# A change to a kernel

A Trainium2 kernel in raw Bass for eight cores. Each change is traced through the code before it is run; then its result is given, and at the end why.

## The inputs

From the reference program:

~~~python
D_MODEL = 1024
BATCH = 8
SEQ = 2048
DEPTH = 1
DEC_BATCH = 128
DEC_SEQ = 1
D_MIX = D_MODEL
C_CONV = D_MIX // 2
CONV_WIDTH = 31
DN_HEADS = 4
DN_DK = (D_MIX - C_CONV) // DN_HEADS
DN_DV = DN_DK
DN_QK = DN_HEADS * DN_DK
DN_V = DN_HEADS * DN_DV
QKV_COLS = 2 * DN_QK + DN_V
SHORT_CONV = 4
DN_CHUNK = 64
N_MEM = 256
MEM_HEADS = 4
MEM_HD = D_MODEL // MEM_HEADS
D_FF = -(-8 * D_MODEL // (3 * 256)) * 256
O_GLU_A = 0
O_GLU_B = C_CONV
O_QKV = 2 * C_CONV
O_Z = O_QKV + QKV_COLS
O_BETA = O_Z + DN_V
O_DECAY = O_BETA + DN_HEADS
IN_COLS = O_DECAY + DN_HEADS
def setup_inputs(seed: int = 0) -> dict:
    key = jax.random.key(seed)
    ks = jax.random.split(key, 32)
    def nrm(k, shape, scale):
        return jax.random.normal(k, shape, jnp.float32) * scale
    def gain(k, shape):
        return 1.0 + 0.05 * jax.random.normal(k, shape, jnp.float32)
    dt = jnp.exp(jax.random.uniform(ks[10], (DEPTH, DN_HEADS), jnp.float32, math.log(1e-3), math.log(1e-1)))
    return {
        'x_prompt': nrm(ks[0], (BATCH, SEQ, D_MODEL), 1.0),
        'x_sample': nrm(ks[1], (DEC_BATCH, DEC_SEQ, D_MODEL), 1.0),
        'mem_prompt': nrm(ks[2], (BATCH, N_MEM, D_MODEL), 1.0),
        'cache_conv': nrm(ks[3], (DEPTH, DEC_BATCH, CONV_WIDTH - 1, C_CONV), 0.5),
        'state_short_conv': nrm(ks[4], (DEPTH, DEC_BATCH, SHORT_CONV - 1, QKV_COLS), 1.0),
        'state_delta': nrm(ks[5], (DEPTH, DEC_BATCH, DN_HEADS, DN_DK, DN_DV), 0.1),
        'cache_mem_k': nrm(ks[6], (DEPTH, DEC_BATCH, N_MEM, MEM_HEADS, MEM_HD), 1.0),
        'cache_mem_v': nrm(ks[7], (DEPTH, DEC_BATCH, N_MEM, MEM_HEADS, MEM_HD), 1.0),
        'norm_mix': gain(ks[8], (DEPTH, D_MODEL)),
        'w_in': nrm(ks[9], (DEPTH, D_MODEL, IN_COLS), D_MODEL ** -0.5),
        'conv_w': nrm(ks[11], (DEPTH, CONV_WIDTH, C_CONV), CONV_WIDTH ** -0.5),
        'conv_b': nrm(ks[12], (DEPTH, C_CONV), 0.02),
        'conv_ln_g': gain(ks[13], (DEPTH, C_CONV)),
        'conv_ln_b': nrm(ks[14], (DEPTH, C_CONV), 0.02),
        'sc_w': nrm(ks[15], (DEPTH, SHORT_CONV, QKV_COLS), SHORT_CONV ** -0.5),
        'a_log': jnp.log(jax.random.uniform(ks[16], (DEPTH, DN_HEADS), jnp.float32, 1.0, 16.0)),
        'dt_bias': dt + jnp.log(-jnp.expm1(-dt)),
        'dn_norm': gain(ks[17], (DEPTH, DN_DV)),
        'w_out': nrm(ks[18], (DEPTH, D_MIX, D_MODEL), D_MIX ** -0.5),
        'norm_mem_q': gain(ks[19], (DEPTH, D_MODEL)),
        'norm_mem_kv': gain(ks[20], (DEPTH, D_MODEL)),
        'w_mq': nrm(ks[21], (DEPTH, D_MODEL, MEM_HEADS * MEM_HD), D_MODEL ** -0.5),
        'w_mk': nrm(ks[22], (DEPTH, D_MODEL, MEM_HEADS * MEM_HD), D_MODEL ** -0.5),
        'w_mv': nrm(ks[23], (DEPTH, D_MODEL, MEM_HEADS * MEM_HD), D_MODEL ** -0.5),
        'w_mo': nrm(ks[24], (DEPTH, MEM_HEADS * MEM_HD, D_MODEL), (MEM_HEADS * MEM_HD) ** -0.5),
        'norm_ffn': gain(ks[25], (DEPTH, D_MODEL)),
        'w_gate': nrm(ks[26], (DEPTH, D_MODEL, D_FF), D_MODEL ** -0.5),
        'w_up': nrm(ks[27], (DEPTH, D_MODEL, D_FF), D_MODEL ** -0.5),
        'w_down': nrm(ks[28], (DEPTH, D_FF, D_MODEL), D_FF ** -0.5),
        'norm_f': gain(ks[29], (D_MODEL,)),
    }
~~~

## The kernel

This version passes the check below. Parts that the changes do not touch are left out, as marked.

~~~python
import numpy as np
import concourse.bass as bass
import concourse.mybir as mybir
from contextlib import ExitStack
from concourse.bass_utils import run_bass_kernel_spmd
F32 = mybir.dt.float32
BF16 = mybir.dt.bfloat16
AF = mybir.ActivationFunctionType
ALU = mybir.AluOpType
AX = mybir.AxisListType
T = 2048
NS = 16
TT = T + NS
NT = 16
D = 1024
# ... lines 16 to 38 left out
NCST = C_ID32 + 32
PC_CONVW, PC_CONVB, PC_LNG, PC_LNB, PC_SCW, PC_DN, PC_ALOG, PC_DTB, PC_W4 = 0, 124, 128, 132, 136, 184, 185, 186, 187
NPC = PC_W4 + 128
PR_GMIX, PR_GMQ, PR_GFFN, PR_GKV, PR_GF, PR_DN4, PR_ALOG, PR_DTB = 0, 1024, 2048, 3072, 4096, 5120, 5632, 5636
NPR = 5640
def make_params(inp):
    pc = np.zeros((128, NPC), np.float32)
    pc[:, PC_CONVW:PC_CONVW + 124] = inp["conv_w"][0].reshape(31, 4, 128).transpose(2, 1, 0).reshape(128, 124)
    pc[:, PC_CONVB:PC_CONVB + 4] = inp["conv_b"][0].reshape(4, 128).T
    pc[:, PC_LNG:PC_LNG + 4] = inp["conv_ln_g"][0].reshape(4, 128).T
    pc[:, PC_LNB:PC_LNB + 4] = inp["conv_ln_b"][0].reshape(4, 128).T
    pc[:, PC_SCW:PC_SCW + 48] = inp["sc_w"][0].reshape(4, 12, 128).transpose(2, 1, 0).reshape(128, 48)
    pc[:, PC_DN] = inp["dn_norm"][0]
    w32 = np.concatenate([inp["conv_w"][0], np.zeros((1, 512), np.float32)])
    pc[:, PC_W4:PC_W4 + 128] = w32.reshape(8, 4, 16, 32).transpose(1, 3, 2, 0).reshape(128, 128)
    pc[:4, PC_ALOG] = inp["a_log"][0]
    pc[:4, PC_DTB] = inp["dt_bias"][0]
    pr = np.zeros((128, NPR), np.float32)
    bc = lambda v: np.broadcast_to(np.asarray(v, np.float32).reshape(1, -1), (128, np.asarray(v).size))
    pr[:, PR_GMIX:PR_GMIX + 1024] = bc(inp["norm_mix"][0])
    pr[:, PR_GMQ:PR_GMQ + 1024] = bc(inp["norm_mem_q"][0])
    pr[:, PR_GFFN:PR_GFFN + 1024] = bc(inp["norm_ffn"][0])
    pr[:, PR_GKV:PR_GKV + 1024] = bc(inp["norm_mem_kv"][0])
    pr[:, PR_GF:PR_GF + 1024] = bc(inp["norm_f"])
    pr[:, PR_DN4:PR_DN4 + 512] = bc(np.tile(inp["dn_norm"][0], 4))
    pr[:, PR_ALOG:PR_ALOG + 4] = bc(inp["a_log"][0])
# ... lines 65 to 71 stand in the diff
class Counts:
    def __init__(self, table):
        self.table = table
        self.now = {}
        self.at = {}
    def up(self, name, by, step):
        self.now[name] = self.now.get(name, 0) + by
        self.at[(name,) + step] = self.now[name]
        return by
# ... lines 81 to 91 left out
    def wait_ge(self, name, value):
        if self.seen.get(name, 0) < value:
            self.seen[name] = value
            self.e.wait_ge(self.sems[name], value)
# ... lines 96 to 102 left out
    def t(self, shape, dt, name):
        nb = 2 if dt == BF16 else 4
        for s in shape[1:]:
            nb *= s
        nb = (nb + 63) // 64 * 64
        assert self.off + nb <= self.top, ("SBUF overflow", name, self.off, nb, self.top)
        self.n += 1
        h = self.nc.alloc_sbuf_tensor_at("%s_%s%d" % (name, self.tag, self.n), list(shape), dt, offset=self.off)
        self.off += nb
        return h
def build_nc():
    first = Counts(None)
    names = ["%s_%s" % (e, s) for e in ("pe", "act", "dve", "pool") for s in STAGES]
    program(bass.Bass("TRN2", target_bir_lowering=False), first, names + list(LOADS) + list(STORES) + ["bar"])
# ... lines 117 to 119 left out
def program(nc, C, names):
    def dr(name, shape, out=False):
        return nc.dram_tensor(name, list(shape), F32, kind="ExternalOutput" if out else "ExternalInput").ap()
    x_p = dr("x_p", [T, D]); x_s = dr("x_s", [NS, D]); mem = dr("mem", [256, D])
    cconv = dr("cconv", [NS * 30, 512]); ssc = dr("ssc", [NS * 3, 1536]); sdel = dr("sdel", [NS * 4, 128, 128])
    cmk = dr("cmk", [NS, 256, 1024]); cmv = dr("cmv", [NS, 256, 1024])
    w_in = dr("w_in", [D, 3080]); w_out = dr("w_out", [D, D]); w_mq = dr("w_mq", [D, D]); w_mk = dr("w_mk", [D, D])
    w_mv = dr("w_mv", [D, D]); w_mo = dr("w_mo", [D, D]); w_gate = dr("w_gate", [D, DFF]); w_up = dr("w_up", [D, DFF])
    w_down = dr("w_down", [DFF, D])
    cst_d = dr("cst", [128, NCST]); pc_d = dr("pc", [128, NPC]); pr_d = dr("pr", [128, NPR])
    gcd = nc.dram_tensor("gcd", [2, 64, 128], F32).ap()
    y_p = dr("y_p", [T, D], True); y_s = dr("y_s", [NS, D], True)
# ... lines 132 to 136 left out
    def up(name, *step):
        return sems[name], C.up(name, 1, step)
    def up16(name, *step):
        return sems[name], C.up(name, 16, step)
    def on(name, *step):
        return name, C.value(name, step)
    ps = [nc.alloc_psum_tensor("ps%d" % i, [128, 512], F32) for i in range(8)]
    psb = [p[:].bitcast(BF16) for p in ps]
    HS = [slice(h * 128, (h + 1) * 128) for h in range(4)]
    BLK = [(i * 512, 512) for i in range(4)] + [(T, NS)]
    BLKM = [(0, 512), (512, 512), (1024, 347), (1371, 347), (1718, 346)]
    BLKF = [(i * 413, 413) for i in range(4)] + [(1652, 412)]
    def rows(t):
        return 128 if t < NT else NS
    A = Alloc(nc, tag="m")
    cst = A.t([128, NCST], F32, "cst")
    pc = A.t([128, NPC], F32, "pc")
# ... lines 154 to 156 left out
    gam = A.t([128, 1024], F32, "gam")
    ident_f = cst[:, C_ID:C_ID + 128]
    Uf = cst[:, C_U:C_U + 128]
    SLf = cst[:, C_SL:C_SL + 128]
    onef = cst[:, C_ONE:C_ONE + 128]
    njunk = A.t([128, 1024], BF16, "njunk")
    nxn = [A.t([128, 1024], BF16, "nxn%d" % i) for i in range(3)]
    nrs = [A.t([128, 8], F32, "nrs%d" % i) for i in range(3)]
# ... lines 165 to 169 left out
    hT = Alloc(nc, offH, offC, "m").t([128, 8, TT], BF16, "hT")
    B = Alloc(nc, offH, offC, "u4")
    U4 = [B.t([128, 4, 1056], BF16, "U4%d" % i) for i in range(2)]
    cT = B.t([128, 4, T], BF16, "cT")
    B = Alloc(nc, offC, offC + 16640, "up")
    upad = [B.t([128, T + 32], BF16, "upad%d" % i) for i in range(4)]
    mT = gam[:].bitcast(BF16).rearrange("p (c n) -> p c n", c=8)
# ... lines 177 to 185 left out
    dn1 = A.t([128, 128], F32, "dn1")
    kdc = A.t([128, 64], F32, "kdc")
    egl = A.t([128, 64], F32, "egl")
    gck = A.t([128, 64], F32, "gck")
    gcp = A.t([128, 64], F32, "gcp")
    rnS = A.t([128, 2, 4, NS], F32, "rnS")
    bgall = A.t([128, 64], F32, "bgall")
# ... lines 193 to 198 stand in the diff
    B = Alloc(nc, mX, mXe, "b")
    xin = [B.t([128, 1024], F32, "xin%d" % i) for i in range(6)]
    prb = B.t([128, 16], F32, "prb")
    negA = B.t([4, 1], F32, "negA")
    gsum = B.t([128, NT, 4], F32, "gsum")
    gts = B.t([4, 2, NS], F32, "gts")
    us = B.t([128, 4, NS, 32], BF16, "us")
    sig = [B.t([128, 512], F32, "sig%d" % i) for i in range(2)]
    cvp = B.t([128, NS, 31], F32, "cvp")
    cvs = B.t([128, 4, NS], F32, "cvs")
    cc_in = B.t([120, 4, 512], F32, "ccin")
# ... lines 210 to 212 left out
    utail = B.t([128, 4, 32], F32, "utail")
    unew_s = B.t([128, 4, NS], F32, "unews")
    B = Alloc(nc, mX, mXe, "q")
    qT = B.t([128, 4, TT], BF16, "qT")
    kT = B.t([128, 4, TT], BF16, "kT")
# ... lines 218 to 239 left out
    ss_in = B.t([48, 1536], F32, "ssin")
# ... lines 241 to 294 left out
    qa = B.t([128, 8, TT], BF16, "qa")
# ... lines 296 to 299 left out
    aoT = Alloc(nc, offH, offC, "at").t([128, 8, TT], BF16, "aoT")
# ... lines 301 to 317 left out
    h3 = B.t([128, 8, TT], BF16, "h3")
# ... lines 319 to 323 left out
    aT = B.t([128, 11, TT], BF16, "aT")
    sgf = [B.t([128, 512], F32, "sgf%d" % i) for i in range(2)]
    def mm8(pe, out, lhs, rhs):
        for kc in range(7):
            pe.e.matmul(out, lhsT=lhs(kc), rhs=rhs(kc), start=(kc == 0), stop=False)
        return pe.e.matmul(out, lhsT=lhs(7), rhs=rhs(7), start=False, stop=True)
    def load_w(pool, dst, wd, r0, nk, c0, ncols, sem, step):
        for k in range(nk):
            pool.e.dma_start(out=dst[:, k, 0:ncols],
                             in_=wd[r0 + k * 128:r0 + (k + 1) * 128, c0:c0 + ncols]).then_inc(*up16(sem, *step))
    def barrier(e, k):
        e.e.drain().then_inc(*up("bar", k, e.name))
# ... lines 336 to 341 stand in the diff
            ready(act, i)
# ... lines 343 to 357 stand in the diff
            act.wait_ge(*on("pe_n", "tp", j))
            act.e.activation(out=dst(i), in_=psb[j % 2].rearrange("p (c n) -> p c n", c=8)[:, :, 0:n],
# ... lines 360 to 380 stand in the diff
        if 0 <= i < L and (j0 + i) % 2 == 1:
            j, n = j0 + i, ns[i]
            dve.wait_ge(*on("pe_n", "tp", j))
            if j == JM:
                dve.wait_ge(*on("dve_n", "xn", JM + 1))
            dve.e.tensor_copy(out=dst(i),
                              in_=psb[j % 2].rearrange("p (c n) -> p c n", c=8)[:, :, 0:n]).then_inc(
                *up("dve_n", "ev", j))
    def norm_pe(pe, j, n):
        pe.wait_ge(*on("dve_n", "xn", j))
        if j >= 2:
            pe.wait_ge(*on("act_n" if j % 2 == 0 else "dve_n", "ev", j - 2))
        for kc in range(8):
            ins = pe.e.transpose(out=psb[j % 2][:, kc * 128:kc * 128 + n],
                                 in_=nxn[j % 3][:n, kc * 128:(kc + 1) * 128], identity=idb[:n, :n])
        ins.then_inc(*up("pe_n", "tp", j))
    def normed(e, j):
        e.wait_ge(*on("act_n", "ev", j - j % 2))
        e.wait_ge(*on("dve_n", "ev", j - 1 + j % 2))
    J1, JM, J2, J3 = 0, 17, 19, 36
    N17 = [128] * 16 + [NS]
    def in_hT(i):
        return hT[:, :, i * 128:i * 128 + N17[i]]
    def by_gam(i):
        return gam
    N19 = N17 + [128, 128]
    def xin_src(i):
        return xin[i % 6][:N19[i], :]
    def xin_ready(e, i):
        e.wait_ge(*on("xin%d" % (i % 6), i))
        if e.name == "dve":
            e.wait_ge(*(on("gam", 0) if i < JM else on("gkv")))
    def in_hT_mT(i):
        return in_hT(i) if i < JM else mT[:, :, (i - JM) * 128:(i - JM + 1) * 128]
    def by_gam_gkv(i):
        return gam if i < JM else gkv
    def x_tile(t):
        return x_p[t * 128:(t + 1) * 128, :] if t < NT else x_s[:, :]
    def sp_start(sp):
        sp.e.dma_start(out=cst[:], in_=cst_d[:, :]).then_inc(*up16("cst"))
        sp.e.dma_start(out=pc[:], in_=pc_d[:, :]).then_inc(*up16("pc"))
        sp.e.dma_start(out=gam[:], in_=pr_d[:, PR_GMIX:PR_GMIX + 1024]).then_inc(*up16("gam", 0))
        sp.e.dma_start(out=gkv[:], in_=pr_d[:, PR_GKV:PR_GKV + 1024]).then_inc(*up16("gkv"))
        for t in range(19):
            if t >= 6:
                sp.wait_ge(*on("dve_n", "xn", t - 6))
            src = x_tile(t) if t < JM else mem[(t - JM) * 128:(t - JM + 1) * 128, :]
            sp.e.dma_start(out=xin[t % 6][:N19[t], :], in_=src).then_inc(*up16("xin%d" % (t % 6), t))
        sp.e.dma_start(out=prb[:, 0:8], in_=pr_d[:, PR_ALOG:PR_ALOG + 8]).then_inc(*up16("prb"))
        for g4 in range(4):
            sp.e.dma_start(out=cc_in[:, g4, :], in_=cconv[g4 * 120:(g4 + 1) * 120, :]).then_inc(*up16("cc"))
        sp.e.dma_start(out=nconv_s[:, 0:29, :],
                       in_=cconv.rearrange("(s j) c -> s j c", j=30)[:, 1:30, :]).then_inc(*up16("out"))
    def dve_consts(dve):
        dve.wait_ge(*on("cst"))
        dve.e.tensor_copy(out=idb[:], in_=cst[:, C_ID:C_ID + 128]).then_inc(*up("dve_c", "idb"))
        dve.e.tensor_copy(out=oneb[:], in_=cst[:, C_ONE:C_ONE + 128]).then_inc(*up("dve_c", "oneb"))
# ... lines 438 to 458 stand in the diff
        act.e.activation(out=prb[:, 8:12], in_=prb[:, 0:4], func=AF.Exp).then_inc(*up("act_g", "prb"))
        act.wait_ge(*on("pc"))
        act.e.activation(out=negA[:], in_=pc[0:4, PC_ALOG:PC_ALOG + 1], func=AF.Exp).then_inc(*up("act_g", "nega"))
        pv = ps[2][:, 0:128].rearrange("p (t c) -> p t c", c=8)
        act.wait_ge(*on("pe_g", "mm"))
        act.e.activation(out=btok[:], in_=pv[:, :, 0:4], func=AF.Exp, scale=-1.0).then_inc(*up("act_g", "bexp"))
        act.wait_ge(*on("dve_g", "add"))
        act.e.activation(out=gsum[:], in_=gsum[:], func=AF.Exp).then_inc(*up("act_g", "gexp"))
        act.wait_ge(*on("act_g", "gexp"))
        act.e.activation(out=gsum[:], in_=gsum[:], func=AF.Ln, bias=1.0).then_inc(*up("act_g", "gln"))
        act.wait_ge(*on("pe_g", "mms"))
        act.e.activation(out=gbS[:, 0, :], in_=ps[3][0:4, 0:NS], func=AF.Exp,
                         scale=-1.0).then_inc(*up("act_g", "sb"))
        act.e.activation(out=gts[:, 0, :], in_=ps[3][0:4, 16:16 + NS], func=AF.Exp,
                         bias=pc[0:4, PC_DTB:PC_DTB + 1]).then_inc(*up("act_g", "sg"))
        act.wait_ge(*on("act_g", "sg"))
        act.e.activation(out=gts[:, 1, :], in_=gts[:, 0, :], func=AF.Ln, bias=1.0).then_inc(*up("act_g", "sl"))
    def dve_gates(dve):
        pv = ps[2][:, 0:128].rearrange("p (t c) -> p t c", c=8)
        dve.wait_ge(*on("act_g", "prb"))
        dve.e.tensor_scalar(out=prb[:, 8:12], in0=prb[:, 8:12], scalar1=-1.0, scalar2=None,
                            op0=ALU.mult).then_inc(*up("dve_g", "prb"))
        dve.wait_ge(*on("act_g", "nega"))
        dve.e.tensor_scalar(out=negA[:], in0=negA[:], scalar1=-1.0, scalar2=None,
                            op0=ALU.mult).then_inc(*up("dve_g", "nega"))
        dve.wait_ge(*on("act_g", "bexp"))
        dve.e.tensor_scalar(out=btok[:], in0=btok[:], scalar1=1.0, scalar2=None,
                            op0=ALU.add).then_inc(*up("dve_g", "b1"))
        dve.e.tensor_tensor(out=gsum[:], in0=pv[:, :, 4:8],
                            in1=prb[:, 4:8].unsqueeze(1).to_broadcast([128, NT, 4]),
                            op=ALU.add).then_inc(*up("dve_g", "add"))
        dve.wait_ge(*on("dve_g", "b1"))
        dve.e.reciprocal(out=btok[:], in_=btok[:]).then_inc(*up("dve_g", "btok"))
        dve.wait_ge(*on("act_g", "gln"))
        dve.wait_ge(*on("dve_g", "prb"))
        dve.e.tensor_tensor(out=gtok[:], in0=gsum[:], in1=prb[:, 8:12].unsqueeze(1).to_broadcast([128, NT, 4]),
                            op=ALU.mult).then_inc(*up("dve_g", "gtok"))
        dve.wait_ge(*on("act_g", "sb"))
        dve.e.tensor_scalar(out=gbS[:, 0, :], in0=gbS[:, 0, :], scalar1=1.0, scalar2=None,
                            op0=ALU.add).then_inc(*up("dve_g", "sb1"))
        dve.wait_ge(*on("dve_g", "sb1"))
        dve.e.reciprocal(out=gbS[:, 0, :], in_=gbS[:, 0, :]).then_inc(*up("dve_g", "sb"))
# ... lines 501 to 517 stand in the diff
            for g4 in range(4):
# ... lines 519 to 589 stand in the diff
            dve.e.tensor_tensor(
                out=cvp[:], in0=us[:, c, :, 0:31],
                in1=pc[:, PC_CONVW + c * 31:PC_CONVW + c * 31 + 31].unsqueeze(1).to_broadcast([128, NS, 31]),
                op=ALU.mult).then_inc(*up("dve_u", "cvp", c))
            dve.wait_ge(*on("dve_u", "cvp", c))
            dve.e.tensor_reduce(out=cvs[:, c, :], in_=cvp[:], axis=AX.X, op=ALU.add).then_inc(*up("dve_u", "cvs", c))
            dve.wait_ge(*on("dve_u", "cvs", c))
            dve.e.tensor_scalar(out=cTs[:, c, :], in0=cvs[:, c, :], scalar1=pc[:, PC_CONVB + c:PC_CONVB + c + 1],
                                scalar2=None, op0=ALU.add).then_inc(*up("dve_u", "cTs", c))
    def sp_glu_stage(sp):
        sp.wait_ge(*on("act_u", "otl"))
        sp.e.dma_start(out=nconv_p[:, :], in_=otl[0:30, :]).then_inc(*up16("out"))
        sp.wait_ge(*on("act_u", "otl2"))
        sp.e.dma_start(out=nconv_s[:, 29, :], in_=otl2[:, :]).then_inc(*up16("out"))
    NQ = 60
    QSL = (2, 0, 1)
    def qi(i):
        ch, bi = i // 5, i % 5
        return ch // 4, ch % 4, ch, bi, BLK[bi][0], BLK[bi][1]
    def pe_q0(pe, i):
        grp, hh, ch, bi, t0, n = qi(i)
# ... lines 611 to 614 left out
        mm8(pe, ps[i % 2][:, 0:n], lambda kc: wsl[QSL[grp]][:, kc, hh * 128:(hh + 1) * 128],
            lambda kc: hT[:, kc, t0:t0 + n]).then_inc(*up("pe_q", "mm", i))
    def pe_q1(pe, i):
        grp, hh, ch, bi, t0, n = qi(i)
# ... lines 619 to 631 left out
    TRI = {i: n for n, i in enumerate(TRS)}
    def pe_q2(pe, i):
        grp, hh, ch, bi, t0, n = qi(i)
# ... lines 635 to 641 left out
        for tl in range(4):
            src = kT[:, hh, t0 + tl * 128:t0 + (tl + 1) * 128] if grp == 1 else vtmp[i % 2][:, HS[tl]]
            ins = pe.e.transpose(out=psb[5 + k % 2][:, HS[tl]], in_=src, identity=idb[:])
        ins.then_inc(*up("pe_q", "tr", i))
    def pe_q3(pe, i):
        grp, hh, ch, bi, t0, n = qi(i)
        if grp == 2:
            return
        pe.wait_ge(*on("dve_q", "sq", i))
# ... lines 651 to 660 left out
    def act_q0(act, i):
        grp, hh, ch, bi, t0, n = qi(i)
        if bi == 4:
            act.wait_ge(*on("pe_q", "mm", i))
            act.e.activation(out=pres[:, ch, :, 3:4], in_=ps[i % 2][:, 0:NS].unsqueeze(2),
                             func=AF.Copy).then_inc(*up("act_q", "psn", ch))
    def act_q1(act, i):
        grp, hh, ch, bi, t0, n = qi(i)
# ... lines 669 to 679 left out
    def act_q2(act, i):
        grp, hh, ch, bi, t0, n = qi(i)
# ... lines 682 to 684 left out
        act.e.activation(out=ktok[:, bi * 4:(bi + 1) * 4, hh * 128:(hh + 1) * 128],
                         in_=psb[5 + TRI[i] % 2][:, 0:512].rearrange("p (t d) -> p t d", t=4),
                         func=AF.Copy).then_inc(*up("act_q", "ktok", i))
    def dve_q0(dve, i):
        grp, hh, ch, bi, t0, n = qi(i)
# ... lines 690 to 718 left out
    def dve_q1(dve, i):
        grp, hh, ch, bi, t0, n = qi(i)
# ... lines 721 to 726 left out
        dve.e.tensor_tensor(out=sqb[i % 2][:, 0:n], in0=src, in1=src, op=ALU.mult).then_inc(*up("dve_q", "sq", i))
    def dve_q2(dve, i):
        grp, hh, ch, bi, t0, n = qi(i)
# ... lines 730 to 737 left out
    def pe_cum(pe):
        pe.wait_ge(*on("dve_g", "gtok"))
# ... lines 740 to 743 left out
        pe.e.matmul(ps[7][:, 256:320], lhsT=onef, rhs=gt, start=True, stop=True).then_inc(*up("pe_g", "cum"))
    def pe_cumT(pe):
        pe.wait_ge(*on("dve_g", "gcq"))
        pe.wait_ge(*on("act_g", "lnr"))
        pe.e.transpose(out=ps[4][0:64, 0:128], in_=gck[:], identity=ident_f)
        pe.e.transpose(out=ps[4][0:64, 128:256], in_=gcq[:], identity=ident_f).then_inc(*up("pe_g", "cumT"))
# ... lines 750 to 752 left out
    def act_cum(act):
# ... lines 754 to 763 left out
        act.e.activation(out=rnS[:, 0, :, :].rearrange("p h s -> p (h s)"), in_=ps[7][:, 0:64], func=AF.Ln,
                         scale=128.0, bias=128e-6).then_inc(*up("act_g", "rq"))
        act.e.activation(out=rnS[:, 1, :, :].rearrange("p h s -> p (h s)"), in_=ps[7][:, 64:128], func=AF.Ln,
                         bias=1e-6).then_inc(*up("act_g", "rk"))
# ... lines 768 to 783 left out
        dve.e.tensor_tensor(out=gcp[:], in0=lnb[:], in1=gcum[:], op=ALU.add).then_inc(*up("dve_g", "gb"))
# ... lines 785 to 791 left out
        sp.e.dma_start(out=dn1[:], in_=pr_d[:, PR_DN4:PR_DN4 + 128]).then_inc(*up16("dn1"))
        sp.wait_ge(*on("act_g", "gcT"))
        sp.e.dma_start(out=gcd.rearrange("a r c -> r a c"), in_=gcT[:].rearrange("r (a c) -> r a c", a=2)).then_inc(
            *up16("gcd"))
# ... lines 796 to 804 left out
        for step in range(NQ + 3):
# ... lines 806 to 834 left out
        for step in range(NQ + 3):
# ... lines 836 to 856 left out
        for step in range(NQ + 3):
# ... lines 858 to 870 left out
        sp.e.dma_start(out=ss_in[:, :], in_=ssc[:, :]).then_inc(*up16("ssin"))
        sp.e.dma_start(out=nsc_s[:, 0:2, :],
                       in_=ssc.rearrange("(s j) c -> s j c", j=3)[:, 1:3, :]).then_inc(*up16("out"))
        sp_cum(sp)
        sp.wait_ge(*on("act_q", "otp", 2))
        sp.e.dma_start(out=nsc_p[:, :], in_=otp[0:3, :]).then_inc(*up16("st_otp", 0))
        sp.wait_ge(*on("act_q", "otp2", 2))
        sp.e.dma_start(out=nsc_s[:, 2, :], in_=otp[:, :]).then_inc(*up16("st_otp", 1))
# ... lines 879 to 937 left out
    def pe_d(pe, t, f):
        s, tk = t % 2, toks(t)
        A, B = ps[2 * s], ps[2 * s + 1]
# ... lines 941 to 1037 left out
    def act_d(act, t, f):
        s = t % 2
        A = ps[2 * s]
# ... lines 1041 to 1068 left out
        elif f == 9:
            act.wait_ge(*on("pe_d", "O", t))
            act.e.activation(out=H24(TTm[t % 2][0:64, :])[:, :, 1, :],
                             in_=A[0:64, 0:256].rearrange("p (h n) -> p h n", h=4), func=AF.Copy,
                             scale=-1.0).then_inc(*up("act_d", "O", t))
# ... lines 1074 to 1104 left out
    def dve_d(dve, t, f):
        s = t % 2
        A, B = ps[2 * s], ps[2 * s + 1]
# ... lines 1108 to 1221 left out
        g, half = j // 2, j % 2
        c, bi = g // 4, g % 4
# ... lines 1224 to 1236 left out
    def act_cve(act, g):
        c, bi = g // 4, g % 4
        act.wait_ge(*on("pe_u", "conv", g))
        act.e.activation(out=cT[:, c, bi * 512:(bi + 1) * 512], in_=ps[6 + g % 2][:, :], func=AF.Identity,
                         bias=pc[:, PC_CONVB + c:PC_CONVB + c + 1]).then_inc(*up("act_u", "cT", g))
# ... lines 1242 to 1272 left out
    def act_ln(act, bi, p):
# ... lines 1274 to 1280 left out
        elif p == 4:
# ... lines 1282 to 1284 left out
            act.e.activation(out=lnv[:, 0:n], in_=lnv[:, 0:n], func=AF.Exp,
                             scale=-0.5).then_inc(*up("act_ln", "r", bi))
        elif p == 7:
            for c in range(4):
                act.wait_ge(*on("dve_ln", "nrm", bi * 4 + c))
                act.e.activation(out=ln_src(c, bi), in_=lnt[c][:, 0:n], func=AF.Silu,
                                 scale=pc[:, PC_LNG + c:PC_LNG + c + 1],
                                 bias=pc[:, PC_LNB + c:PC_LNB + c + 1]).then_inc(*up("act_ln", "c", bi * 4 + c))
# ... lines 1293 to 1336 left out
        wd, od, half = KVL[li]
# ... lines 1338 to 1398 left out
        od, half = KVL[li][1:]
        sp.wait_ge(*on("act_kv", "e", v))
        sp.e.dma_start(out=od[i * 128:(i + 1) * 128, half * 512:(half + 1) * 512],
                       in_=mo_f[i][:]).then_inc(*up16("st_mo%d" % i, li * 2 + i))
# ... lines 1403 to 1415 left out
        sp.e.dma_start(out=S0[s % 2][:],
                       in_=sdel[s * 4:(s + 1) * 4, :, :].rearrange("h d e -> d h e")).then_inc(
            *up16("S0_%d" % (s % 2), k))
    def sp_dstore(sp, s):
        sp.wait_ge(*on("dve_ds", "Sn", s))
        sp.e.dma_start(out=ndel_s[s * 4:(s + 1) * 4, :, :].rearrange("h d e -> d h e"),
                       in_=Sn[s % 2][:]).then_inc(*up16("st_sn%d" % (s % 2), s))
# ... lines 1423 to 1567 left out
        for bi in range(5):
# ... lines 1569 to 1607 left out
        for i, step in enumerate(main):
# ... lines 1609 to 1678 left out
        sp.e.dma_start(out=gam[:], in_=pr_d[:, PR_GMQ:PR_GMQ + 1024]).then_inc(*up16("gam", 2))
# ... lines 1680 to 1711 left out
        for step in range(NT + 4):
# ... lines 1713 to 1724 left out
        for step in range(NT + 4):
            norm_act(act, J2, x1_src, N17, x1_ready, in_h2, step, (0, 1, 3))
    def dve_out(dve):
        for step in range(NT + 4):
# ... lines 1729 to 1741 left out
    def h2_block(kc, bi):
        t0, n = BLKM[bi]
# ... lines 1744 to 1754 left out
    def act_mq(act):
        for c in range(8):
            for bi, (t0, n) in enumerate(BLKM):
                g = c * 5 + bi
                act.wait_ge(*on("pe_mq", "qa", g))
                act.e.activation(out=qa[:, c, t0:t0 + n], in_=ps[g % 2][:, 0:n], func=AF.Copy,
                                 scale=1.0 / 16).then_inc(*up("act_mq", "qa", g))
# ... lines 1762 to 1789 left out
    def act_at1(act, t):
# ... lines 1791 to 1794 left out
        for h in range(4):
            ins = act.e.activation(out=ex[p][:, h * 256:(h + 1) * 256],
                                   in_=ps[2 * p + h // 2][:, (h % 2) * 256:(h % 2) * 256 + 256], func=AF.Exp,
                                   bias=msm[p][:, 3:4], accum_out=msm[p][:, 4 + h:5 + h])
# ... lines 1799 to 1803 left out
        dve.e.reciprocal(out=m[:, 8:12], in_=m[:, 4:8]).then_inc(*up("dve_at", "rc", t))
# ... lines 1805 to 1847 left out
        for step in range(NT + 3):
# ... lines 1849 to 1855 left out
        for step in range(1, NT + 3):
# ... lines 1857 to 1865 left out
        for step in range(NT + 3):
# ... lines 1867 to 1944 left out
        for half in range(2):
            ins = act.e.activation(out=oall[:, half * 512:(half + 1) * 512], in_=ps[half][0:64, :], func=AF.Copy)
        ins.then_inc(*up("act_as", "oall"))
    def dve_sattn(dve):
# ... lines 1949 to 1968 left out
        dve.e.reciprocal(out=smm[:, 3:4], in_=smm[:, 2:3]).then_inc(*up("dve_as", "rc"))
        dve.wait_ge(*on("dve_as", "rc"))
# ... lines 1971 to 1980 left out
    def x2_ready(e, i):
        if e.name == "act":
            e.wait_ge(*on("dve_mo", "x1", i))
        else:
            e.wait_ge(*on("gam", 3))
    def in_h3(i):
        return h3[:, :, i * 128:i * 128 + N17[i]]
    def pe_mo(pe):
        pe.wait_ge(*on("wmo", 1))
        for step in range(NT + 4):
# ... lines 1991 to 1996 left out
            for half in range(2):
                mm8(pe, ps[(t % 3) * 2 + 2 + half][:n, :], lambda kc: aoT[:, kc, c0:c0 + n],
                    lambda kc: wmo[half][:, kc, :]).then_inc(*up("pe_mo", "mm", t, half))
# ... lines 2000 to 2002 left out
        for step in range(NT + 4):
            norm_act(act, J3, x1_src, N17, x2_ready, in_h3, step, (0, 1, 3))
    def dve_mo(dve):
        for step in range(NT + 4):
# ... lines 2007 to 2022 left out
    def sp_ffn(sp):
        sp.e.dma_start(out=gam[:], in_=pr_d[:, PR_GFFN:PR_GFFN + 1024]).then_inc(*up16("gam", 3))
        sp.wait_ge(*on("dve_n", "xn", J3 + 16))
        sp.e.dma_start(out=gam[:], in_=pr_d[:, PR_GF:PR_GF + 1024]).then_inc(*up16("gam", 4))
        for t in range(NT + 1):
            sp.wait_ge(*on("dve_f", "y", t))
            dst = y_p[t * 128:(t + 1) * 128, :] if t < NT else y_s[:, :]
            sp.e.dma_start(out=dst, in_=x1[:rows(t), t, :]).then_inc(*up16("st_y", t))
# ... lines 2031 to 2037 left out
    def pool_ffn(pool):
        pool_gu(pool, 0)
        for idx, (fh, gi) in enumerate(GU):
            if idx + 1 < len(GU):
                pool_gu(pool, idx + 1)
            if gi == 2 or gi == 4:
# ... lines 2044 to 2046 left out
                load_w(pool, wdn[half], w_down, fh * 1408, 11, half * 512, 512, "wdn%d" % half, (fh,))
    def pe_ffn(pe):
        normed(pe, J3 + 16)
        pe.wait_ge(*on("dve_mo", "x1", NT))
        for fh in range(2):
            for gi in range(6):
# ... lines 2053 to 2055 left out
                for cc in range(2 if gi < 5 else 1):
                    for bi, (t0, n) in enumerate(BLKF):
                        q = FQI[(fh, gi, cc, bi)]
# ... lines 2059 to 2063 left out
                        mm8(pe, ps[bg][:, 0:n], lambda kc: wg[sl][:, kc, cc * 128:(cc + 1) * 128],
                            lambda kc: h3[:, kc, t0:t0 + n])
                        mm8(pe, ps[bu][:, 0:n], lambda kc: wu[sl][:, kc, cc * 128:(cc + 1) * 128],
                            lambda kc: h3[:, kc, t0:t0 + n]).then_inc(*up("pe_f", "gu", q))
# ... lines 2068 to 2078 left out
    def act_ffn(act):
        for q, (fh, gi, cc, bi) in enumerate(FQ):
# ... lines 2081 to 2084 left out
            act.e.activation(out=sgf[q % 2][:, 0:n], in_=ps[(q % 4) * 2][:, 0:n],
                             func=AF.Silu).then_inc(*up("act_f", "sg", q))
        for t in range(NT + 1):
            n = rows(t)
            act.wait_ge(*on("dve_f", "x", FDI[(1, 1, t)]))
            act.wait_ge(*on("act_f", "sq", t - 1) if t >= 1 else on("act_n", "sq", J3 + 16))
            if t >= 2:
                act.wait_ge(*on("dve_f", "y", t - 2))
            act.e.activation(out=njunk[:n, :], in_=x1[:n, t, :], func=AF.Square,
                             accum_out=fs[t % 2][:n, 0:1]).then_inc(*up("act_f", "sq", t))
            act.wait_ge(*on("dve_f", "ms", t))
            act.e.activation(out=fs[t % 2][:n, 2:3], in_=fs[t % 2][:n, 1:2],
                             func=AF.Sqrt).then_inc(*up("act_f", "sd", t))
    def dve_ffn(dve):
        for fh in range(2):
            if fh == 1:
                dve.wait_ge(*on("pe_f", "dn", FDI[(0, 1, 16)]))
            for q, (qfh, gi, cc, bi) in enumerate(FQ):
                if qfh != fh:
                    continue
                t0, n = BLKF[bi]
                dve.wait_ge(*on("act_f", "sg", q))
                dve.e.tensor_tensor(out=aT[:, gi * 2 + cc, t0:t0 + n], in0=ps[(q % 4) * 2 + 1][:, 0:n],
                                    in1=sgf[q % 2][:, 0:n], op=ALU.mult).then_inc(*up("dve_f", "a", q))
            for half in range(2):
                hs = slice(half * 512, (half + 1) * 512)
                for t in range(17):
# ... lines 2112 to 2115 left out
                    dve.e.tensor_tensor(out=x1[:n, t, hs], in0=ps[r % 8][:n, :], in1=x1[:n, t, hs],
                                        op=ALU.add).then_inc(*up("dve_f", "x", r))
# ... lines 2118 to 2120 left out
    def dve_fnorm(dve, t):
        n, f = rows(t), fs[t % 2]
        if t == 0:
            dve.wait_ge(*on("gam", 4))
        dve.wait_ge(*on("act_f", "sq", t))
        dve.e.tensor_scalar(out=f[:n, 1:2], in0=f[:n, 0:1], scalar1=1.0 / 1024, scalar2=1e-6, op0=ALU.mult,
                            op1=ALU.add).then_inc(*up("dve_f", "ms", t))
        dve.wait_ge(*on("act_f", "sd", t))
        dve.e.reciprocal(out=f[:n, 3:4], in_=f[:n, 2:3]).then_inc(*up("dve_f", "rc", t))
        dve.wait_ge(*on("dve_f", "rc", t))
        dve.e.scalar_tensor_tensor(out=x1[:n, t, :], in0=x1[:n, t, :], scalar=f[:n, 3:4], in1=gam[:n, :],
                                   op0=ALU.mult, op1=ALU.mult).then_inc(*up("dve_f", "y", t))
# ... lines 2133 to 2142 stand in the diff
        barrier(pe, 1)
        for step in WEAVE:
            pe_step(pe, *step)
        barrier(pe, 2)
        pe_out(pe)
        pe_mq(pe)
        pe_attn(pe)
        barrier(pe, 3)
        pe_sattn(pe)
        barrier(pe, 4)
        pe_mo(pe)
# ... lines 2154 to 2163 stand in the diff
        barrier(act, 1)
        for step in WEAVE:
            act_step(act, *step)
        barrier(act, 2)
        act_out(act)
        act_mq(act)
        act_attn(act)
        barrier(act, 3)
        act_sattn(act)
        barrier(act, 4)
        act_mo(act)
        act_ffn(act)
# ... lines 2176 to 2185 stand in the diff
        dve.e.memset(Sst[:], 0.0).then_inc(*up("dve_d", "S0"))
        dve.e.memset(Sb[0][:], 0.0).then_inc(*up("dve_d", "Sb0"))
        for i in range(2):
            dve.e.memset(H24(TTm[i][64:128, :])[:, :, 0, :], 0.0).then_inc(*up("dve_d", "TT0"))
        for step in WEAVE:
            dve_step(dve, *step)
# ... lines 2192 to 2206 left out
        for step in WEAVE:
# ... lines 2208 to 2219 left out
    def sp_program(e):
        sp = Eng(e, "sp", sems)
# ... lines 2222 to 2228 left out
        for step in WEAVE:
            sp_step(sp, *step)
        sp.wait_ge(*on("dve_d", "S", NT - 1))
        sp.e.dma_start(out=ndel_p.rearrange("h d e -> d h e"), in_=H4(Sst[:])).then_inc(*up16("out"))
# ... lines 2233 to 2251 left out
def kernel(**inputs):
# ... lines 2253 to 2256 left out
    cst = make_consts()
    pc, pr = make_params(inp)
    f = lambda a: np.ascontiguousarray(a, dtype=np.float32)
    shared = {
        "w_in": f(inp["w_in"][0]), "w_out": f(inp["w_out"][0]), "w_mq": f(inp["w_mq"][0]), "w_mk": f(inp["w_mk"][0]),
        "w_mv": f(inp["w_mv"][0]), "w_mo": f(inp["w_mo"][0]), "w_gate": f(inp["w_gate"][0]),
        "w_up": f(inp["w_up"][0]), "w_down": f(inp["w_down"][0]), "cst": cst, "pc": pc, "pr": pr,
# ... lines 2264 to 2292 left out
~~~

## The check

Each version is built for the chip and then run in the instruction-level simulator with its race detector on. The run must end, and the outputs must be finite and agree with the reference within bounds. A version can fail by a data race, a semaphore race, a deadlock, NaN or inf, wrong values, a read of memory that it has not written, or a refusal by the build. The simulator fills memory that was never written with NaN and refuses most reads of bytes that still belong to an earlier tile.

## Change 1, to the kernel above

~~~diff
--- before.py
+++ after.py
@@ -65,7 +65,7 @@
     pr[:, PR_DTB:PR_DTB + 4] = bc(inp["dt_bias"][0])
     return pc, pr
 STAGES = ("c", "n", "g", "u", "ln", "q", "z", "d", "ds", "o", "kv", "mq", "at", "as", "mo", "f")
-LOADS = ("sh0", "sh1", "cst", "pc", "gam", "xin0", "xin1", "xin2", "xin3", "xin4", "xin5", "w0", "w1", "w2", "prb", "cc", "ssin", "dn1", "gcd", "R0", "R1", "S0_0", "S0_1",
+LOADS = ("sh0", "sh1", "cst", "pc", "gam", "xin0", "xin1", "xin2", "xin3", "xin4", "xin5", "w0", "w1", "w2", "wga", "prb", "cc", "ssin", "dn1", "gcd", "R0", "R1", "S0_0", "S0_1",
          "wo", "xr0", "xr1", "gkv", "wk0", "wk1", "wq", "KV0", "KV1", "KV2", "KV3", "KV4", "KV5", "wmo",
          "gu0", "gu1", "wdn0", "wdn1")
 STORES = ("out", "st_sn0", "st_sn1", "st_mo0", "st_mo1", "st_y", "st_otp")
@@ -193,6 +193,7 @@
     cTs = A.t([128, 4, NS], BF16, "cTs")
     dTs = A.t([128, 4, NS], BF16, "dTs")
     id32b = A.t([128, 32], BF16, "id32b")
+    wga = A.t([128, 8, 8], BF16, "wga")
     m_w = A.off
     wsl = [A.t([128, 8, 512], BF16, "wsl%d" % i) for i in range(3)]
     A1 = A
@@ -336,6 +337,14 @@
         e.wait_ge("bar", 5 * (k + 1))
     def norm_act(act, j0, src, ns, ready, dst, step, lags=(0, 1, 2)):
         L = len(ns)
+        ir = step - lags[1]
+        if 0 <= ir < L:
+            j, n = j0 + ir, ns[ir]
+            act.wait_ge(*on("act_n", "sq", j))
+            if j >= 3:
+                act.wait_ge(*on("dve_n", "xn", j - 3))
+            act.e.activation(out=nrs[j % 3][:n, 1:2], in_=nrs[j % 3][:n, 0:1], func=AF.Ln, scale=1.0 / 1024,
+                             bias=1e-6).then_inc(*up("act_n", "ln", j))
         i = step - lags[0]
         if 0 <= i < L:
             j, n = j0 + i, ns[i]
@@ -343,15 +352,14 @@
             if j >= 1:
                 act.wait_ge(*on("act_n", "sq", j - 1))
             if j >= 3:
-                act.wait_ge(*on("dve_n", "xn", j - 3))
+                act.wait_ge(*on("act_n", "ln", j - 3))
             act.e.activation(out=njunk[:n, :], in_=src(i), func=AF.Square,
                              accum_out=nrs[j % 3][:n, 0:1]).then_inc(*up("act_n", "sq", j))
-        i = step - lags[1]
-        if 0 <= i < L:
-            j, n = j0 + i, ns[i]
-            act.wait_ge(*on("dve_n", "ms", j))
-            act.e.activation(out=nrs[j % 3][:n, 2:3], in_=nrs[j % 3][:n, 1:2],
-                             func=AF.Sqrt).then_inc(*up("act_n", "sd", j))
+        if 0 <= ir < L:
+            j, n = j0 + ir, ns[ir]
+            act.wait_ge(*on("act_n", "ln", j))
+            act.e.activation(out=nrs[j % 3][:n, 3:4], in_=nrs[j % 3][:n, 1:2], func=AF.Exp,
+                             scale=-0.5).then_inc(*up("act_n", "rc", j))
         i = step - lags[2]
         if 0 <= i < L and (j0 + i) % 2 == 0:
             j, n = j0 + i, ns[i]
@@ -360,21 +368,13 @@
                              func=AF.Copy).then_inc(*up("act_n", "ev", j))
     def norm_dve(dve, j0, src, ns, ready, dst, gain, step, lags=(0, 1, 2)):
         L = len(ns)
-        i = step - lags[0]
-        if 0 <= i < L:
-            j, n = j0 + i, ns[i]
-            dve.wait_ge(*on("act_n", "sq", j))
-            dve.e.tensor_scalar(out=nrs[j % 3][:n, 1:2], in0=nrs[j % 3][:n, 0:1], scalar1=1.0 / 1024, scalar2=1e-6,
-                                op0=ALU.mult, op1=ALU.add).then_inc(*up("dve_n", "ms", j))
         i = step - lags[1]
         if 0 <= i < L:
             j, n = j0 + i, ns[i]
-            dve.wait_ge(*on("act_n", "sd", j))
-            dve.e.reciprocal(out=nrs[j % 3][:n, 3:4], in_=nrs[j % 3][:n, 2:3]).then_inc(*up("dve_n", "rc", j))
             if j >= 3:
                 dve.wait_ge(*on("pe_n", "tp", j - 3))
             ready(dve, i)
-            dve.wait_ge(*on("dve_n", "rc", j))
+            dve.wait_ge(*on("act_n", "rc", j))
             dve.e.scalar_tensor_tensor(out=nxn[j % 3][:n, :], in0=src(i), scalar=nrs[j % 3][:n, 3:4],
                                        in1=gain(i)[:n, :], op0=ALU.mult, op1=ALU.mult).then_inc(*up("dve_n", "xn", j))
         i = step - lags[2]
@@ -438,21 +438,21 @@
         dve.e.tensor_scalar(out=onesc[:], in0=cst[:, C_ONE:C_ONE + 128], scalar1=1.0 / 512, scalar2=None,
                             op0=ALU.mult).then_inc(*up("dve_c", "onesc"))
     def pool_start(pool):
-        load_w(pool, wsl[2], w_in, 0, 8, 3072, 8, "w2", ("g",))
         load_w(pool, wsl[0], w_in, 0, 8, 0, 512, "w0", ("ua",))
         load_w(pool, wsl[1], w_in, 0, 8, 512, 512, "w1", ("ub",))
-        pool.wait_ge(*on("pe_g", "mms"))
+        load_w(pool, wga, w_in, 0, 8, 3072, 8, "wga", ())
         load_w(pool, wsl[2], w_in, 0, 8, 1024, 512, "w2", ("q",))
     def pe_gates(pe):
-        pe.wait_ge(*on("w2", "g"))
+        pe.wait_ge(*on("wga"))
         normed(pe, J1 + 16)
+        pe.wait_ge(*on("dve_u", "u", NU - 1))
         for t in range(NT):
             ins = mm8(pe, ps[2][:, t * 8:t * 8 + 8], lambda kc: hT[:, kc, t * 128:(t + 1) * 128],
-                      lambda kc: wsl[2][:, kc, 0:8])
+                      lambda kc: wga[:, kc, :])
         ins.then_inc(*up("pe_g", "mm"))
         for half in range(2):
             ins = mm8(pe, ps[3][0:4, half * 16:half * 16 + NS],
-                      lambda kc: wsl[2][:, kc, half * 4:half * 4 + 4], lambda kc: hT[:, kc, T:TT])
+                      lambda kc: wga[:, kc, half * 4:half * 4 + 4], lambda kc: hT[:, kc, T:TT])
         ins.then_inc(*up("pe_g", "mms"))
     def act_gates(act):
         act.wait_ge(*on("prb"))
@@ -501,17 +501,10 @@
         dve.wait_ge(*on("act_g", "sl"))
         dve.e.tensor_scalar(out=gbS[:, 1, :], in0=gts[:, 1, :], scalar1=negA[:, 0:1], scalar2=None,
                             op0=ALU.mult).then_inc(*up("dve_g", "sg"))
-    def pe_glu(pe, c):
-        for bi, (t0, n) in enumerate(BLK):
-            g = c * 5 + bi
-            ba, bb = (g % 2) * 2, (g % 2) * 2 + 1
-            if g >= 2:
-                pe.wait_ge(*on("dve_u", "u", g - 2))
-            mm8(pe, ps[ba][:, 0:n], lambda kc: wsl[0][:, kc, c * 128:(c + 1) * 128],
-                lambda kc: hT[:, kc, t0:t0 + n])
-            mm8(pe, ps[bb][:, 0:n], lambda kc: wsl[1][:, kc, c * 128:(c + 1) * 128],
-                lambda kc: hT[:, kc, t0:t0 + n]).then_inc(*up("pe_u", "glu", g))
-    def pe_glu_stage(pe):
+    def glu_unit(g):
+        bi, c = g // 4, g % 4
+        return bi, c, BLK[bi][0], BLK[bi][1], 2 + (g % 2) * 2
+    def pe_cc(pe):
         pe.wait_ge(*on("cc"))
         pe.wait_ge(*on("cst"))
         for c in range(4):
@@ -519,71 +512,98 @@
                 k = c * 4 + g4
                 if k >= 2:
                     pe.wait_ge(*on("act_u", "cc", k - 2))
-                pe.e.transpose(out=ps[4 + k % 2][:, 0:120], in_=cc_in[:, g4, c * 128:(c + 1) * 128],
+                pe.e.transpose(out=ps[6 + k % 2][:, 0:120], in_=cc_in[:, g4, c * 128:(c + 1) * 128],
                                identity=ident_f[0:120, 0:120]).then_inc(*up("pe_u", "cc", k))
-        pe.wait_ge(*on("w0", "ua"))
-        pe.wait_ge(*on("w1", "ub"))
-        pe.wait_ge(*on("act_g", "sg"))
-        pe.wait_ge(*on("dve_g", "add"))
-        for c in range(4):
-            pe_glu(pe, c)
-        pe.wait_ge(*on("dve_u", "u", 18))
+    def pe_glu(pe, g):
+        bi, c, t0, n, b = glu_unit(g)
+        if g == 0:
+            pe.wait_ge(*on("w0", "ua"))
+            pe.wait_ge(*on("w1", "ub"))
+        normed(pe, min(bi * 4 + 3, 16))
+        if g >= 2:
+            pe.wait_ge(*on("dve_u", "u", g - 2))
+        mm8(pe, ps[b][:, 0:n], lambda kc: wsl[0][:, kc, c * 128:(c + 1) * 128], lambda kc: hT[:, kc, t0:t0 + n])
+        mm8(pe, ps[b + 1][:, 0:n], lambda kc: wsl[1][:, kc, c * 128:(c + 1) * 128],
+            lambda kc: hT[:, kc, t0:t0 + n]).then_inc(*up("pe_u", "glu", g))
+    def act_glu(act, g):
+        bi, c, t0, n, b = glu_unit(g)
+        act.wait_ge(*on("pe_u", "glu", g))
+        if g >= 2:
+            act.wait_ge(*on("dve_u", "u", g - 2))
+        act.e.activation(out=sig[g % 2][:, 0:n], in_=ps[b + 1][:, 0:n], func=AF.Exp, scale=-1.0).then_inc(
+            *up("act_u", "sig", g))
+    def dve_glu(dve, g):
+        bi, c, t0, n, b = glu_unit(g)
+        dve.wait_ge(*on("act_u", "sig", g))
+        dve.e.tensor_scalar(out=sig[g % 2][:, 0:n], in0=sig[g % 2][:, 0:n], scalar1=1.0, scalar2=None,
+                            op0=ALU.add).then_inc(*up("dve_u", "sig1", g))
+        dve.wait_ge(*on("dve_u", "sig1", g))
+        dve.e.reciprocal(out=sig[g % 2][:, 0:n], in_=sig[g % 2][:, 0:n]).then_inc(*up("dve_u", "sigr", g))
+        dve.wait_ge(*on("dve_u", "sigr", g))
+        if bi < 4:
+            ins = dve.e.tensor_tensor(out=upad[c][:, 30 + t0:30 + t0 + 512], in0=ps[b][:, 0:512],
+                                      in1=sig[g % 2][:, 0:512], op=ALU.mult)
+            if bi == 3:
+                ins.then_inc(*up("dve_u", "utail", c))
+                ins = dve.e.tensor_tensor(out=utail[:, c, 0:30], in0=ps[b][:, 482:512], in1=sig[g % 2][:, 482:512],
+                                          op=ALU.mult)
+        else:
+            ins = dve.e.tensor_tensor(out=unew_s[:, c, :], in0=ps[b][:, 0:NS], in1=sig[g % 2][:, 0:NS], op=ALU.mult)
+        ins.then_inc(*up("dve_u", "u", g))
+    NU = 20
+    LAGU = 6
+    def pe_front(pe):
+        for step in range(NU + LAGU):
+            if 0 <= step - 2 < 19:
+                norm_pe(pe, J1 + step - 2, N19[step - 2])
+            if step == 10:
+                pe_cc(pe)
+            if 0 <= step - LAGU < NU:
+                pe_glu(pe, step - LAGU)
+        pe_gates(pe)
+        pe.wait_ge(*on("dve_u", "u", NU - 1))
+        pe.wait_ge(*on("act_u", "cc", 15))
         for c in range(4):
             ins = pe.e.transpose(out=ps[4][0:30, c * 128:(c + 1) * 128], in_=utail[:, c, 0:30], identity=ident_f)
         ins.then_inc(*up("pe_u", "otl"))
-        pe.wait_ge(*on("dve_u", "u", 19))
         for c in range(4):
             ins = pe.e.transpose(out=ps[5][0:NS, c * 128:(c + 1) * 128], in_=unew_s[:, c, :], identity=ident_f)
         ins.then_inc(*up("pe_u", "otl2"))
-    def act_glu(act, c):
-        for bi, (t0, n) in enumerate(BLK):
-            g = c * 5 + bi
-            act.wait_ge(*on("pe_u", "glu", g))
-            if g >= 2:
-                act.wait_ge(*on("dve_u", "u", g - 2))
-            act.e.activation(out=sig[g % 2][:, 0:n], in_=ps[(g % 2) * 2 + 1][:, 0:n],
-                             func=AF.Sigmoid).then_inc(*up("act_u", "sig", g))
-        act.wait_ge(*on("dve_u", "u", c * 5 + 4))
-        act.e.activation(out=us[:, c, :, 30:31], in_=unew_s[:, c, :].unsqueeze(2),
-                         func=AF.Copy).then_inc(*up("act_u", "us", c))
-    def act_glu_stage(act):
+    def act_front(act):
+        for step in range(NU + LAGU):
+            norm_act(act, J1, xin_src, N19, xin_ready, in_hT_mT, step)
+            if step == 10:
+                for c in range(4):
+                    for g4 in range(4):
+                        k = c * 4 + g4
+                        act.wait_ge(*on("pe_u", "cc", k))
+                        act.e.activation(out=us[:, c, g4 * 4:(g4 + 1) * 4, 0:30],
+                                         in_=ps[6 + k % 2][:, 0:120].rearrange("p (s j) -> p s j", j=30),
+                                         func=AF.Copy).then_inc(*up("act_u", "cc", k))
+            if 0 <= step - LAGU < NU:
+                act_glu(act, step - LAGU)
+        act.wait_ge(*on("dve_u", "u", NU - 1))
         for c in range(4):
-            for g4 in range(4):
-                k = c * 4 + g4
-                act.wait_ge(*on("pe_u", "cc", k))
-                act.e.activation(out=us[:, c, g4 * 4:(g4 + 1) * 4, 0:30],
-                                 in_=ps[4 + k % 2][:, 0:120].rearrange("p (s j) -> p s j", j=30),
-                                 func=AF.Copy).then_inc(*up("act_u", "cc", k))
-        act.wait_ge(*on("pc"))
-        for c in range(4):
-            act_glu(act, c)
+            act.e.activation(out=us[:, c, :, 30:31], in_=unew_s[:, c, :].unsqueeze(2),
+                             func=AF.Copy).then_inc(*up("act_u", "us", c))
+        act_gates(act)
         act.wait_ge(*on("pe_u", "otl"))
         act.e.activation(out=otl[0:30, :], in_=ps[4][0:30, :], func=AF.Copy).then_inc(*up("act_u", "otl"))
         act.wait_ge(*on("pe_u", "otl2"))
         act.e.activation(out=otl2[:, :], in_=ps[5][0:NS, :], func=AF.Copy).then_inc(*up("act_u", "otl2"))
-    def dve_glu_stage(dve):
+    def dve_front(dve):
         for c in range(4):
             dve.e.memset(upad[c][:, 0:30], 0.0).then_inc(*up("dve_u", "pad"))
             dve.e.memset(upad[c][:, 30 + T:32 + T], 0.0).then_inc(*up("dve_u", "pad"))
         dve.wait_ge(*on("pc"))
         dve.wait_ge(*on("cst"))
         dve.e.tensor_copy(out=id32b[:], in_=cst[:, C_ID32:C_ID32 + 32]).then_inc(*up("dve_u", "id32"))
+        for step in range(NU + LAGU):
+            norm_dve(dve, J1, xin_src, N19, xin_ready, in_hT_mT, by_gam_gkv, step)
+            if 0 <= step - LAGU < NU:
+                dve_glu(dve, step - LAGU)
+        dve_gates(dve)
         for c in range(4):
-            for bi, (t0, n) in enumerate(BLK):
-                g = c * 5 + bi
-                ba = (g % 2) * 2
-                dve.wait_ge(*on("act_u", "sig", g))
-                if bi < 4:
-                    ins = dve.e.tensor_tensor(out=upad[c][:, 30 + t0:30 + t0 + 512], in0=ps[ba][:, 0:512],
-                                              in1=sig[g % 2][:, 0:512], op=ALU.mult)
-                    if bi == 3:
-                        ins.then_inc(*up("dve_u", "utail", c))
-                        ins = dve.e.tensor_tensor(out=utail[:, c, 0:30], in0=ps[ba][:, 482:512],
-                                                  in1=sig[g % 2][:, 482:512], op=ALU.mult)
-                else:
-                    ins = dve.e.tensor_tensor(out=unew_s[:, c, :], in0=ps[ba][:, 0:NS], in1=sig[g % 2][:, 0:NS],
-                                              op=ALU.mult)
-                ins.then_inc(*up("dve_u", "u", g))
             dve.wait_ge(*on("act_u", "us", c))
             if c >= 1:
                 dve.wait_ge(*on("dve_u", "cvs", c - 1))
@@ -2133,10 +2153,7 @@
     def pe_program(e):
         pe = Eng(e, "pe", sems)
         pe.wait_ge(*on("dve_c", "idb"))
-        for i in range(19):
-            norm_pe(pe, J1 + i, N19[i])
-        pe_gates(pe)
-        pe_glu_stage(pe)
+        pe_front(pe)
         barrier(pe, 0)
         pe_qkv(pe)
         pe_z(pe)
@@ -2154,10 +2171,7 @@
         pe_ffn(pe)
     def act_program(e):
         act = Eng(e, "act", sems)
-        for step in range(21):
-            norm_act(act, J1, xin_src, N19, xin_ready, in_hT_mT, step)
-        act_gates(act)
-        act_glu_stage(act)
+        act_front(act)
         barrier(act, 0)
         act_qkv(act)
         act_z(act)
@@ -2176,10 +2190,7 @@
     def dve_program(e):
         dve = Eng(e, "dve", sems)
         dve_consts(dve)
-        for step in range(21):
-            norm_dve(dve, J1, xin_src, N19, xin_ready, in_hT_mT, by_gam_gkv, step)
-        dve_gates(dve)
-        dve_glu_stage(dve)
+        dve_front(dve)
         barrier(dve, 0)
         dve_qkv(dve)
         barrier(dve, 1)
~~~

### Trace

1. Hunks in order.
- `LOADS` gains the semaphore "wga". A bf16 [128, 8, 8] tile `wga` is allocated before `m_w`, 128 bytes per partition.
- `norm_act` replaces Sqrt with Ln into column 1 of `nrs` and Exp(-0.5) into column 3. Its steps are "ln" and "rc" on `act_n`; "sd" goes.
- `norm_dve` loses the "ms" op and the reciprocal. "xn" now waits for `act_n` "rc".
- `pool_start` loads `wga`, and the wait on `pe_g` "mms" before the q load into `wsl[2]` goes.
- `pe_gates` reads `wga` and also waits for `dve_u` "u" 19.
- GLU becomes units of `g = bi*4 + c` on banks 2..5, the conv-cache transposes move to banks 6 and 7, and Sigmoid becomes Exp, add and reciprocal.
- `pe_front`, `act_front` and `dve_front` weave the norms (19 tiles), the cache transposes (at step 10) and the GLU (lag 6) into 26 steps. The program functions call them.

2. New tile and weights. `wga` is written by `load_w(pool, wga, w_in, 0, 8, 3072, 8, "wga", ())`, eight DMAs totalling 128, and read after `pe.wait_ge(*on("wga"))`. The write precedes the read under the same name. The q load into `wsl[2]` no longer has an earlier tenant, since `pe_gates` reads `wga`, so the dropped wait protected a read that is gone. Growth is 128 bytes; the total cannot be formed because the allocator lines are left out.

3. `nrs` columns, three slots. At j = 3 the Square rewrites column 0 of slot 0; its last reader is Ln 0, closed by `act.wait_ge(*on("act_n", "ln", j - 3))`. Ln 3 rewrites column 1, read by Exp 0. It waits for "xn" 0, which waited for "rc" 0. Exp 3 rewrites column 3, read by "xn" 0, covered by that same wait in front of Ln 3. ACT's own read-after-write pairs are held by the waits on "sq" and "ln".

4. Does the norm weave run alone? Act step s issues Ln(s-1), Square(s), Exp(s-1) and an even ev(s-2). Dve step s issues xn(s-1) and an odd ev(s-2). Ln(s-1) needs xn(s-4), from dve step s-3. xn(s-1) needs Exp from act step s and tp(s-4) from pe step s-2. ev(s-2) needs tp(s-2), which opens pe step s. No cycle arises among these three engines. For J2 and J3, the old "ms" at dve step s already needed Square(s-1), and the residual for tile s-1 came in the dve step before. The new "rc" needs nothing later.

5. GLU readiness. g = 0 is at step 6: `normed(3)` needs act ev 2 (step 4) and dve ev 3 (step 5). g = 4 at step 10 needs ev 6 and ev 7 (steps 8 and 9). g = 12 at step 18 needs ev 14 and ev 15 (steps 16 and 17). g = 16 at step 22 needs ev 16 (step 18). Each lies in an earlier step.

6. PSUM banks. Transposes use 0 and 1, GLU 2/3 and 4/5, and cache transposes 6 and 7. Unit g reuses the banks of g-2 after "u" g-2, which followed "sig" g-2, the other reader. Gates enter banks 2 and 3 after "u" 19; `utail` transposes enter 4 and 5 after the same value. The Trainium skill's PSUM page warns that two engines on one bank and quadrant at once is an error; these waits separate them.

7. Step 10, the cache transposes. On the PE, `if step == 10: pe_cc(pe)` starts with `pe.wait_ge(*on("cc"))`. Where are the "cc" DMAs issued? In `sp_start`, which no hunk touches. Its loop `for t in range(19)` has `if t >= 6: sp.wait_ge(*on("dve_n", "xn", t - 6))`, and only after it come "prb" and the four `cc_in` loads, giving 64. The last loop wait, t = 18, is for "xn" 12. So the SP queue cannot issue any "cc" load before DVE has finished xn 12.

8. Can xn 12 happen while the PE stands at step 10? By then the PE has issued norm_pe for j = 0..8 (step 10 does j = 8 before `pe_cc`). In `norm_dve`, j = 12 first does `dve.wait_ge(*on("pe_n", "tp", j - 3))`, that is tp 9. Transposes j = 9 belong to PE step 11, behind the blocked wait. This alone closes the cycle: PE waits for "cc", SP waits for xn 12, DVE needs tp 9, and tp 9 sits behind the PE's wait.

9. How far do the others get? Act step 10 issues Ln 9, Square 10, Exp 9 and ev 8, then blocks on `act.wait_ge(*on("pe_u", "cc", k))` with k = 0. Dve step 10 issues xn 9; its ev belongs to an even tile, so ACT does that one; then `dve_glu(4)` waits for "sig" 4, which ACT issues only after its cache copies. DVE therefore stops with xn 9 as the largest. SP needs xn 10 at t = 16 and stops there. Six `xin` slots hold tiles up to 15, and nothing advances.

10. Is there another escape? `on("cc")` carries no step, so the value is the final 64 from all four loads. The wait calls `wait_ge` unless `seen` already holds that value, and this is the PE's first use of "cc". The SP queue runs its waits in order, so the later DMA cannot pass. The earlier kernel put `pe_glu_stage` after all 19 norm transposes, so xn 12 was finished without the PE needing "cc"; moving that wait to step 10 is what creates the cycle. It does not depend on DMA timing.

11. Remaining places. `upad` memsets move earlier than the norms. `upad` starts at `offC`, where the printed `hT` allocation ends; the offsets themselves are left out. Ln with bias 1e-6 is a form already used in `act_cum`. The ev of tiles 17 and 18 into `mT` (over `gam`) comes after "xn" 18, so the gain is no longer read.

12. Weighing. The cycle PE → "cc" → SP → xn 12 → tp 9 → PE is certain on every schedule and is met at step 10, before gates or later stages run. No earlier access in the printed lines shows a race, and the build shows no visible refusal. The forecast is that the run stops in a deadlock.

Verdict before the run: it deadlocks (chance of passing: 3 in 100).

### Result

The version deadlocked.

~~~text
DeadlockException: Deadlock detected!
simulate(): machine quiescent with 5 timeline(s) still parked — deadlock:
  Core 0: SP waits for DVE, DVE waits for ACT, ACT waits for PE, PE waits for SP.
  Core 0: SP is stuck at I-280 (EventSemaphore, just before kernel.py:428): dve_n (Sem137) is 14 and must be >= 15. DVE I-3813 (TensorScalarPtr, kernel.py:378) would add 1, but comes 8 instructions after I-3805, where DVE is stuck; 64 more instructions would add to it.
  Core 0: DVE is stuck at I-3805 (EventSemaphore, just before kernel.py:538): act_u (Sem121) is 4 and must be >= 21. ACT I-886 (Activation, kernel.py:580) would add 1, but comes 1 instruction after I-885, where ACT is stuck; 53 more instructions would add to it.
  Core 0: ACT is stuck at I-885 (EventSemaphore, just before kernel.py:580): pe_u (Sem161) is 4 and must be >= 5. PE I-6838 (Matmult, kernel.py:515) would add 1, but comes 2 instructions after I-6836, where PE is stuck; 49 more instructions would add to it.
  Core 0: PE is stuck at I-6836 (EventSemaphore, just before kernel.py:515): cc (Sem124) is 0 and must be >= 64. SP I-287 (DMACopy, kernel.py:431) would add 16, but comes 7 instructions after I-280, where SP is stuck; 3 more instructions would add to it.
  Core 0: PL is stuck at I-3077 (EventSemaphore, just before kernel.py:333): bar (Sem123) is 1 and must be >= 5. ACT I-1060 (Drain, just before kernel.py:852) would add 1, but comes 175 instructions after I-885, where ACT is stuck; 23 more instructions would add to it.
~~~

## Trying a fix

Steps 7 to 9 of the trace already found this cycle. SP I-280 is stuck with dve_n at 14 of 15, so the "cc" loads behind it, from I-287, are never issued. PE I-6836 has cc at 0 of 64, ACT has pe_u at 4 of 5, and DVE has act_u at 4 of 21.

~~~diff
--- before.py
+++ after.py
@@ -423,4 +423,7 @@
         sp.e.dma_start(out=gkv[:], in_=pr_d[:, PR_GKV:PR_GKV + 1024]).then_inc(*up16("gkv"))
         for t in range(19):
+            if t == 6:
+                for g4 in range(4):
+                    sp.e.dma_start(out=cc_in[:, g4, :], in_=cconv[g4 * 120:(g4 + 1) * 120, :]).then_inc(*up16("cc"))
             if t >= 6:
                 sp.wait_ge(*on("dve_n", "xn", t - 6))
@@ -428,6 +431,4 @@
             sp.e.dma_start(out=xin[t % 6][:N19[t], :], in_=src).then_inc(*up16("xin%d" % (t % 6), t))
         sp.e.dma_start(out=prb[:, 0:8], in_=pr_d[:, PR_ALOG:PR_ALOG + 8]).then_inc(*up16("prb"))
-        for g4 in range(4):
-            sp.e.dma_start(out=cc_in[:, g4, :], in_=cconv[g4 * 120:(g4 + 1) * 120, :]).then_inc(*up16("cc"))
         sp.e.dma_start(out=nconv_s[:, 0:29, :],
                        in_=cconv.rearrange("(s j) c -> s j c", j=30)[:, 1:30, :]).then_inc(*up16("out"))
~~~

The four "cc" loads are now issued before the SP's first wait for "xn", so the PE's wait at step 10 depends on no norm. Their total stays 64, and cc_in is a separate tile of the same allocator as xin. "prb" stays after the loop, but its readers come after the weave. The remaining risk is a race that the deadlock hid, such as the earlier upad memsets over a left-out tenant; that seems unlikely. Chance of passing: 86 in 100.

The patched version passed the check.

The run confirms that the deadlock is gone and that no fault was hiding behind it in the simulator; the patched version was not run on a chip. The patch cures the fault: the four "cc" loads are now issued ahead of the SP's first wait for "xn". It gives up no part of the weave; the four loads only move ahead of the `xin` loads from tile 6 on and of the `prb` load. Calling `pe_cc` after all 19 norm transposes, with ACT's copies moved too, would also break the cycle, but it would take the cache transposes out of the norm steps.

## Why change 1 failed

The rule is in the code: an SP DMA is issued only after the SP waits ahead of it have passed. In the earlier kernel the PE waited for "cc" only after all the norm transposes, so every wait in the SP's loop could be met without it.

A chip would hang too (not run): the waits are real semaphore waits, a DMA's wait is taken on the issuing sequencer before dispatch, and the Trainium skill's debugging-hangs page lists unsatisfiable semaphore waits as a cause.

The trace in hindsight. Steps 7 to 9 decided it, and they hold. Step 6 is loose in one detail: the `utail` transposes enter bank 4 only, and bank 5 takes those of `unew_s`.

Step 8 and step 12 name the cycle through xn 12 and tp 9. That one is real in the code, but the reported one is the one of step 9, which also passes through ACT.

Step 2's space total and step 11's `upad` offsets rested on left-out lines. The patched version keeps that layout, the `nrs` reuse and the bank plan, and its run reported nothing there. The build settles the space total; the run settles the other doubts for the simulator only.

To carry over. When a change moves a wait on a load earlier, find where that load sits on its issuing queue, and check that every wait ahead of it there can be met by work that neither comes after the moved wait on its engine nor depends on such work.
